# A change to a kernel

A Trainium2 kernel in raw Bass for eight cores. Each change is traced through the code before it is run; then its result is given, and at the end why.

## The inputs

From the reference program:

~~~python
D_MODEL = 1024
BATCH = 4
SEQ = 4096
DEPTH = 2
PLE_DIM = 256
POOL_WINDOWS = (2, 4, 8, 16)
N_POOL_GROUPS = 4
POOL_WIDTH = D_MODEL
POOL_GROUP_DIM = POOL_WIDTH // N_POOL_GROUPS
SGU_WIDTH = D_MODEL
SGU_CHUNK = 128
SGU_GROUPS = 8
SGU_GROUP_DIM = SGU_WIDTH // SGU_GROUPS
N_BRANCH = 2
IN_WIDTH = POOL_WIDTH + 2 * SGU_WIDTH + N_BRANCH * D_MODEL
D_FF = 4 * D_MODEL
EPS = 1e-6
kernel_name = "hybrid_pool_sgu_gated_block"
def setup_inputs(seed: int = 0) -> dict:
    key = jax.random.key(seed)
    ks = jax.random.split(key, 24)
    def nrm(k, shape, scale):
        return jax.random.normal(k, shape, jnp.float32) * scale
    def gain(k, shape):
        return 1.0 + 0.05 * jax.random.normal(k, shape, jnp.float32)
    L, D = DEPTH, D_MODEL
    return {
        "x": nrm(ks[0], (BATCH, SEQ, D), 1.0),
        "p": nrm(ks[1], (DEPTH, BATCH, SEQ, PLE_DIM), 1.0),
        "pre_mix_g": gain(ks[2], (L, D)),
        "w_in": nrm(ks[3], (L, D, IN_WIDTH), D ** -0.5),
        "b_in": nrm(ks[4], (L, IN_WIDTH), 0.02),
        "pool_w": nrm(ks[5], (L, N_POOL_GROUPS, POOL_GROUP_DIM, POOL_GROUP_DIM), POOL_GROUP_DIM ** -0.5),
        "pool_scale": gain(ks[6], (L, POOL_WIDTH)),
        "sgu_ln_g": gain(ks[7], (L, SGU_WIDTH)),
        "sgu_ln_b": nrm(ks[8], (L, SGU_WIDTH), 0.02),
        "sgu_w_s": nrm(ks[9], (L, SGU_GROUPS, SGU_CHUNK, SGU_CHUNK), SGU_CHUNK ** -0.5),
        "sgu_b_s": 1.0 + 0.1 * jax.random.normal(ks[10], (L, SGU_GROUPS, SGU_CHUNK), jnp.float32),
        "w_pa": nrm(ks[11], (L, POOL_WIDTH, D), POOL_WIDTH ** -0.5),
        "w_pb": nrm(ks[12], (L, SGU_WIDTH, D), SGU_WIDTH ** -0.5),
        "w_o": nrm(ks[13], (L, D, D), D ** -0.5),
        "post_mix_g": gain(ks[14], (L, D)),
        "pre_ffn_g": gain(ks[15], (L, D)),
        "w_ff1": nrm(ks[16], (L, D, D_FF), D ** -0.5),
        "w_ff2": nrm(ks[17], (L, D_FF, D), D_FF ** -0.5),
        "post_ffn_g": gain(ks[18], (L, D)),
        "w_ple_gate": nrm(ks[19], (L, D, D), D ** -0.5),
        "w_ple_proj": nrm(ks[20], (L, PLE_DIM, D), PLE_DIM ** -0.5),
        "post_ple_g": gain(ks[21], (L, D)),
    }
~~~

## The kernel

This version passes the check below. Parts that the changes do not touch are left out, as marked.

~~~python
import numpy as np
import concourse.bass as bass
import concourse.mybir as mybir
from contextlib import ExitStack
from concourse.bass_utils import run_bass_kernel_spmd
F32 = mybir.dt.float32
BF16 = mybir.dt.bfloat16
AF = mybir.ActivationFunctionType
ALU = mybir.AluOpType
D = 1024
L = 2
NCORES = 8
OWN = 2048
HALO = 128
NTOK = OWN + HALO
TT = 512
NTILE = 4
OWN0 = 32
COLS = OWN0 + TT
EPS = 1e-6
NBLK = 36
NCONST = L * 96 + 128 + 80
NWBUF = 4
BLK = 4096
SHORT_POOLW, SHORT_PROJ = 10, 34
V_PREMIX, V_POSTMIX, V_PREFFN, V_POSTFFN, V_POSTPLE, V_PSCALE, V_LNG, V_LNB = range(8)
# ... lines 27 to 33 left out
NS_COL = 0.417
# ... lines 35 to 40 left out
class Op:
    __slots__ = ("i", "eng", "fns", "ns", "deps", "sem", "inc", "table", "nominal", "late", "tok", "users",
                 "left", "ready", "end", "due")
    def __init__(self, i, eng, fns, ns, deps, sem, inc, table, nominal, late):
        self.i, self.eng, self.fns, self.ns, self.deps = i, eng, fns, ns, deps
# ... lines 46 to 52 left out
class Prog:
    ENG = ("pe", "act", "dve", "pool", "sp")
# ... lines 55 to 61 left out
    def add_sem(self, key, handle):
        self.semh[key] = handle
    def _record(self, eng, fns, ns, reads, writes, sem, inc, table=None, late=0.0):
# ... lines 65 to 72 left out
        op = Op(len(self.ops), eng, fns, ns, deps, sem, inc, table, self.clock, late)
# ... lines 74 to 83 left out
    def op(self, eng, ns, fn, reads=(), writes=(), table=None, late=0.0):
        return self._record(eng, [fn], ns, reads, writes, eng, 1, table, late)
    def group(self, fns, ns, reads=(), writes=()):
        return self._record("pe", fns, ns, reads, writes, "pe", 1)
    def dma(self, eng, sem, fn, ns, reads=(), writes=()):
        return self._record(eng, [fn], ns, reads, writes, sem, 16)
# ... lines 90 to 107 left out
    def _backward(self):
# ... lines 109 to 119 left out
        while n:
            best = None
            for k in self.ENG:
                if k in self.FREE:
                    ps = pools[k]
# ... lines 125 to 173 left out
    def _forward(self):
# ... lines 175 to 191 left out
        while left:
            best = None
            for k in self.ENG:
                if k in self.FREE:
                    ps = pools[k]
# ... lines 197 to 199 left out
                    pick, key = None, None
                    for o in ps:
# ... lines 202 to 206 left out
                        if key is None or (x, o.i) < key:
                            pick, key = o, (x, o.i)
# ... lines 209 to 253 left out
    def build(self, final_eng, final):
# ... lines 255 to 260 left out
        for k in self.ENG:
            seen = {}
            q = self.q[k]
            for o in order[k]:
# ... lines 265 to 267 left out
                q.append(lambda e, fn=o.fns[-1], s=s, n=o.inc: fn(e).then_inc(s, n))
            if k == final_eng:
                self._waits(k, final, seen, q)
    def _waits(self, k, deps, seen, q):
        need = {}
        for d in deps:
            key, val = d.tok
# ... lines 275 to 278 left out
            if need.get(key, 0) < val:
                need[key] = val
        for key, val in need.items():
            seen[key] = val
            s = self.semh[key]
            q.append(lambda e, s=s, val=val: e.wait_ge(s, val))
def R(n, const=False):
    return [Res(const) for _ in range(n)]
def act_ns(n, psum, ptrs=0):
    return (136.0 if psum else 190.0) + 0.833 * n + 93.0 * ptrs
def dve_ns(n, psum, rate=1.0):
    return (115.0 if psum else 185.0) + 1.042 * n / rate
def build_nc():
    nc = bass.Bass("TRN2", target_bir_lowering=False)
    xT = nc.dram_tensor("xT", [128, 8, NTOK], F32, kind="ExternalInput").ap()
    pT = nc.dram_tensor("pT", [L, 128, 2, NTOK], F32, kind="ExternalInput").ap()
    wst = nc.dram_tensor("wst", [L, NBLK, 128, BLK], F32, kind="ExternalInput").ap()
    cpack_d = nc.dram_tensor("cpack", [128, NCONST], F32, kind="ExternalInput").ap()
    bvrow_d = nc.dram_tensor("bvrow", [2, L * 1024], F32, kind="ExternalInput").ap()
# ... lines 298 to 303 stand in the diff
            return es.enter_context(nc.sbuf_tensor(name, shape, dt))
        WB = sb("WB", [128, NWBUF, BLK], BF16)
        BF = sb("BF", [128, 1024], F32)
        WSB = sb("WSB", [128, 1024], BF16)
        VB2 = sb("VB2", [2, L * 1024], BF16)
        CPACK = sb("CPACK", [128, NCONST], F32)
        CV = CPACK[:, 0:L * 64]
        BIN = CPACK[:, L * 64:L * 96]
        CM = CPACK[:, L * 96:L * 96 + 128]
        PC = CPACK[:, L * 96 + 128:NCONST]
        ONEB = sb("ONEB", [128, 128], BF16)
# ... lines 315 to 317 left out
        TMP = sb("TMP", [128, 3, 528], F32)
        S1 = sb("S1", [128, COLS], F32)
        S2 = sb("S2", [128, COLS], F32)
        ZH = sb("ZH", [128, L, 8, 16], F32)
        T16 = sb("T16", [128, 16], F32)
        ST = sb("ST", [128, 2, 2, 6], F32)
        MVA = sb("MVA", [128, 2, 5, 2], F32)
# ... lines 325 to 331 stand in the diff
        rZH = [R(8) for _ in range(L)]
        rC, rOne = Res(), Res()
        rRSTD, rNMR = Res(), Res()
        class Stream:
            def __init__(self, s):
                self.s = s
                n = "AB"[s]
                self.xoff = 16 if s == 0 else 32
                self.X = sb("X" + n, [128, 8, COLS - self.xoff], F32)
                self.rX = R(8)
                self.off, self.U, self.rU, self.cb = [], [], [], []
                for i in range(7):
                    off = (0 if i in (0, 6) else 16) if s == 0 else 32
                    self.off.append(off)
                    self.rU.append(R(8))
                    self.cb.append((COLS - off) * 2)
                both = sb("U56" + n, [128, 8 * (2 * COLS - self.off[5] - self.off[6])], BF16)
                w5 = 8 * (COLS - self.off[5])
# ... lines 350 to 363 left out
                for key in ("x", "o", "p", "e0", "e1"):
                    P.add_sem(key + n, es.enter_context(nc.semaphore("s_" + key + n)))
            def u(self, i, c, a, b):
                w = COLS - self.off[i]
                o = self.off[i]
                return self.U[i][:, c * w + a - o: c * w + b - o]
# ... lines 370 to 385 left out
            def x(self, c, a, b):
                return self.X[:, c, a - self.xoff: b - self.xoff]
            def rb(self, a, b):
                return self.RB[:, a - self.xoff: b - self.xoff]
        SA, SB = Stream(0), Stream(1)
# ... lines 391 to 394 left out
        psn = [0]
        def banks(n):
            b = psn[0]
            if b + n > 8:
                b = 0
            psn[0] = (b + n) % 8
            return list(range(b, b + n))
# ... lines 402 to 406 left out
        def blocks(a, b):
            n = b - a
            if n <= 512:
                return [(a, n)]
            h = n // 2
            return [(a, h), (a + h, h)]
        def ps(bks, cbl):
            w = cbl[0][1]
            if len(bks) == 1:
                return PS[:, bks[0], 0:w]
# ... lines 417 to 431 stand in the diff
        def w_take(n):
            i = wstate["cons"]
            wstate["cons"] += n
            return [(i + j) % NWBUF for j in range(n)]
        def cv(l, vi, c):
            col = (l * 8 + vi) * 8 + c
            return CV[:, col:col + 1]
        def load_first():
            for d in range(4):
                P.dma("sp" if d % 2 == 0 else "act", "f%d" % d, lambda e, d=d: e.dma_start(
                    out=SA.X[:, 2 * d:2 * d + 2, :], in_=xT[:, 2 * d:2 * d + 2, HALO - 16:HALO + TT]), 2000.0,
                    writes=SA.rX[2 * d:2 * d + 2])
                if d == 0:
                    P.dma("act", "cst", lambda e: e.dma_start(out=CPACK[:], in_=cpack_d), 700.0, writes=[rC])
# ... lines 446 to 448 left out
            w_issue(SA.rX)
# ... lines 450 to 452 left out
        def load_x(S, t):
            a = OWN0 if t else 16
            c0 = HALO + t * TT - (OWN0 - a)
# ... lines 456 to 465 left out
        rC.const = rOne.const = True
# ... lines 467 to 472 left out
        NTH = SA.flat(1, 4224, 1024, BF16)
        rNTH = SA.rr(1, 4224, 6272)
        VTH = SA.flat(4, 4224, 1024)
        rVTH = SA.rr(4, 4224, 8320)
        def load_x_early(S, t):
            c0 = HALO + t * TT
# ... lines 479 to 497 left out
        def sgu_setup2(l):
            wsf, rwsf = rw[0]
            for hh in range(2):
                bk = banks(1)
                P.group([lambda e, bk=bk, hh=hh: e.matmul(
                    PS[:, bk[0], :], ONEF[:], wsf[:, hh * 512:(hh + 1) * 512], start=True, stop=True)],
                    4 * 512 * NS_COL, reads=[rOne] + rwsf, writes=[rPS[bk[0]]])
                for h4 in range(4):
                    h = hh * 4 + h4
                    sl = slice(h * 128, (h + 1) * 128)
                    P.op("dve", dve_ns(128, True), lambda e, bk=bk, h4=h4, sl=sl, h=h: e.scalar_tensor_tensor(
                        out=BF[:, sl], in0=PS[:, bk[0], h4 * 128:(h4 + 1) * 128], scalar=cv(l, V_LNB, h),
                        in1=BF[:, sl], op0=ALU.mult, op1=ALU.add),
                        reads=[rPS[bk[0]], rC, rBF], writes=[rBF])
        def bias_setup():
            v = SB.flat(2, 0, 2048)[0:2, :]
            vh = SB.flat(3, 0, 2048, BF16)[0:2, :]
            vf = SB.flat(4, 0, 2048)[0:2, :]
            r2, r3, r4 = SB.rU[2], SB.rU[3], SB.rU[4]
            P.dma("sp", "bv", lambda e: e.dma_start(out=v, in_=bvrow_d), 300.0, writes=r2)
            P.op("dve", 1200.0, lambda e: e.tensor_copy(out=vh, in_=v), reads=r2, writes=r3)
            P.op("dve", 1200.0, lambda e: e.tensor_copy(out=vf, in_=vh), reads=r3, writes=r4)
            P.op("dve", 2300.0, lambda e: e.scalar_tensor_tensor(
# ... lines 521 to 531 stand in the diff
        def rsqrt_of(dst, rdst, bks, cbl):
            n = sum(w for _, w in cbl)
            P.op("act", act_ns(n, True, 1), lambda e: e.activation(
                out=sv(dst, cbl), in_=ps(bks, cbl), func=AF.Ln, bias=EPSC[:, 0:1], scale=1.0 / D),
                reads=[rPS[bk] for bk in bks] + [rOne], writes=[rdst], table="ln")
            P.op("act", act_ns(n, False), lambda e: e.activation(out=dst, in_=dst, func=AF.Exp, scale=-0.5),
                 reads=[rdst], writes=[rdst], table="ln")
        class Pass:
            def __init__(self, S, st, l):
                self.S, self.l = S, l
                self.t = 2 * st + S.s
                self.halo = self.t == 0
                self.zr = ((0 if l == 0 else 16) if self.halo else OWN0, COLS)
                self.r = (16 if (self.halo and l == 0) else OWN0, COLS)
                self.cbs = blocks(*self.r)
                self.zcbs = blocks(*self.zr)
                self.n = self.r[1] - self.r[0]
                self.early = st > 0 and l == 0
                self.last = l == L - 1
            def sq(self, dc, a, b):
# ... lines 552 to 557 stand in the diff
                return self.S.x(dc, a, b), [self.S.rX[dc]]
            def premix_squares(self):
                a, b = (16, COLS) if self.halo else (OWN0, COLS)
                for dc in range(8):
                    xi, rx = self.xin(dc, a, b)
                    P.op("act", act_ns(b - a, False), lambda e, dc=dc, xi=xi: e.activation(
                        out=self.sq(dc, a, b), in_=xi, func=AF.Square), reads=rx, writes=self.rsq(dc))
            def premix_norm(self):
                S, l = self.S, self.l
                a, b = (16, COLS) if self.halo else (OWN0, COLS)
                cbl = blocks(a, b)
                bks = tail_ones(self.sq, self.rsq, cbl)
                rsqrt_of(S.rb(a, b), S.rRB, bks, cbl)
                for dc in range(8):
                    xi, rx = self.xin(dc, a, b)
                    P.op("dve", dve_ns(b - a, False), lambda e, dc=dc, xi=xi: e.scalar_tensor_tensor(
                        out=S.u(0, dc, a, b), in0=xi, scalar=cv(l, V_PREMIX, dc), in1=S.rb(a, b),
                        op0=ALU.mult, op1=ALU.mult), reads=rx + [S.rRB, rC], writes=[S.rU[0][dc]])
# ... lines 576 to 592 left out
            def fm(self, b, rhs, rrhs, nk, evac, cbl=None, fis=range(4), kstride=512, kouter=False, perk=False,
                   after=None):
                cbl = cbl or self.cbs
                n = sum(w for _, w in cbl)
                fis = list(fis)
                def mm(bk, k, fi, c0, w):
                    return lambda e: e.matmul(PS[:, bk, 0:w], WB[:, b, k * kstride + fi * 128: k * kstride + (fi + 1) * 128],
                                              rhs(k, c0, c0 + w), start=(k == 0), stop=(k == nk - 1))
                if kouter:
                    per = 4 // len(cbl)
                    for s0 in range(0, len(fis), per):
                        sub = fis[s0:s0 + per]
                        bkm = {fi: banks(len(cbl)) for fi in sub}
                        allb = [rPS[bk] for fi in sub for bk in bkm[fi]]
                        for k in range(nk):
                            fns = [mm(bkm[fi][ci], k, fi, c0, w) for fi in sub for ci, (c0, w) in enumerate(cbl)]
                            P.group(fns, n * len(sub) * NS_COL, reads=[rW[b]] + rrhs(k), writes=allb)
                            if k % 2 and k < nk - 1:
                                yield
                        for fi in sub:
                            evac(fi, bkm[fi])
                        yield
                    return
                for idx, fi in enumerate(fis):
                    bks = banks(len(cbl))
                    wr = [rPS[bk] for bk in bks]
                    step = 1 if (perk and idx == 0) else 8
                    for k0 in range(0, nk, step):
                        ks = range(k0, k0 + step)
                        fns = [mm(bks[ci], k, fi, c0, w) for k in ks for ci, (c0, w) in enumerate(cbl)]
                        P.group(fns, n * step * NS_COL, reads=[rW[b]] + [r for k in ks for r in rrhs(k)], writes=wr)
                        if k0 + step < nk and (k0 + step) % 8 == 0:
                            yield
                    evac(fi, bks)
                    if after is not None:
                        after(fi)
                    yield
            def h(self, k, a, b):
                return self.S.u(0, k, a, b)
            def rh(self, k):
                return [self.S.rU[0][k]]
            def z_half(self, b, half):
                S = self.S
                def evac(fi, bks):
# ... lines 637 to 690 left out
            def v_stage(self, bs):
                S, l = self.S, self.l
                for c in self.chunks():
                    for half in range(2):
# ... lines 695 to 705 left out
                        fns = [lambda e, k=k, lhs=lhs, b=b, bk=bk: e.matmul(
# ... lines 707 to 723 left out
            def v_normed(self):
                S = self.S
                for c in self.chunks():
                    if c < 0:
                        src, rs, dst, rd = VTH, rVTH, NTH, rNTH
                    else:
                        src, rs = self.vt(c)
# ... lines 731 to 734 left out
            def in_half(self, b, unit, func, table, bcol, half, after=None):
                S, l = self.S, self.l
                x0, x1 = self.r
                def evac(fi, bks):
# ... lines 739 to 750 left out
            def gb_half(self, b, half):
                return self.in_half(b, 5, AF.Sigmoid, "sigmoid", 24, half,
                                    after=lambda fi: self.sgu_head(half * 4 + fi))
            def sgu_gate(self, h, src, rs, a, b):
# ... lines 755 to 764 left out
                P.op("dve", dve_ns(n, True), lambda e: e.scalar_tensor_tensor(
                    out=out, in0=in0, scalar=cv(l, V_LNG, h), in1=in1, op0=ALU.mult, op1=ALU.add),
                    reads=rs + [rC, rBF], writes=[rTMP[tb]])
                P.op("dve", dve_ns(n, False), lambda e: e.tensor_tensor(
                    out=S.u(3, h, a, b), in0=TMP[:, tb, 0:n], in1=S.u(3, h, a, b), op=ALU.mult),
                    reads=[rTMP[tb], S.rU[3][h]], writes=[S.rU[3][h]])
            def sgu_halo(self):
                bk = banks(1)[0]
                fns = [lambda e, h=h: e.matmul(
                    PS[:, bk, h * 16:(h + 1) * 16], NTH[:, h * 128:(h + 1) * 128],
                    WSB[:, h * 128 + 112:(h + 1) * 128], start=True, stop=True) for h in range(8)]
                P.group(fns, 600.0, reads=rNTH + [rWSB], writes=[rPS[bk]])
                for h in range(8):
                    self.sgu_gate(h, PS[:, bk, h * 16:(h + 1) * 16], [rPS[bk]], 16, 32)
            def sgu_head(self, h):
                S = self.S
                bk = banks(1)[0]
                fns = [lambda e, c=c: e.matmul(
                    PS[:, bk, c * 128:(c + 1) * 128], S.flat(2, c * 2048 + h * 256, 128, BF16),
# ... lines 784 to 817 stand in the diff
                def evac(fi, bks):
                    oc = half * 4 + fi
                    ga = sv(S.u(4, oc, a, b), self.cbs)
# ... lines 821 to 827 stand in the diff
                a, b = self.r
                def evac(fi, bks):
                    oc = half * 4 + fi
                    gb = S.u(5, oc, a, b)
                    P.op("dve", dve_ns(self.n, True), lambda e: e.tensor_tensor(
                        out=sv(gb, self.cbs), in0=ps(bks, self.cbs), in1=sv(gb, self.cbs), op=ALU.mult),
                        reads=[rPS[bk] for bk in bks] + [S.rU[5][oc]], writes=[S.rU[5][oc]])
                    P.op("dve", dve_ns(self.n, False, 2), lambda e: e.tensor_tensor(
                        out=gb, in0=gb, in1=S.u(4, oc, a, b), op=ALU.add),
                        reads=[S.rU[5][oc], S.rU[4][oc]], writes=[S.rU[5][oc]])
                yield from self.fm(blk, lambda k, c0, c1: S.u(3, k, c0, c1), lambda k: [S.rU[3][k]], 8, evac,
                                   perk=(half == 0))
                w_done(S)
            def evac_O(self, units, oc, bks, vi):
                S, l = self.S, self.l
# ... lines 843 to 851 stand in the diff
                        reads=rp + [rC], writes=ro)
                else:
                    P.op("dve", dve_ns(self.n, True), lambda e: e.tensor_scalar(
                        out=sv(o, self.cbs), in0=ps(bks, self.cbs), scalar1=cv(l, vi, oc), scalar2=None, op0=ALU.mult),
                        reads=rp + [rC], writes=ro)
            def o_half(self, blk, half):
                S = self.S
                yield from self.fm(blk, lambda k, c0, c1: S.u(5, k, c0, c1), lambda k: [S.rU[5][k]], 8,
# ... lines 860 to 869 stand in the diff
                a, b = self.r
                n = self.n
                for d0 in range(0, 8, 2):
                    o, ro = S.f(units, d0, a, b, 2)
                    P.op("dve", dve_ns(2 * n, False), lambda e, o=o: e.tensor_tensor(
                        out=o, in0=o, in1=S.rb(a, b).unsqueeze(1).broadcast_to([128, 2, n]), op=ALU.mult),
                        reads=ro + [S.rRB], writes=ro)
                    if vi is None:
                        xv = S.X[:, d0:d0 + 2, a - S.xoff: b - S.xoff]
                        P.op("dve", dve_ns(2 * n, False), lambda e, o=o, xv=xv: e.tensor_tensor(
                            out=xv, in0=xv, in1=o, op=ALU.add), reads=ro + S.rX[d0:d0 + 2], writes=S.rX[d0:d0 + 2])
                    for dc in (d0, d0 + 1):
                        if vi is not None:
                            o1, ro1 = S.f(units, dc, a, b)
                            P.op("dve", dve_ns(n, False), lambda e, dc=dc, o1=o1: e.scalar_tensor_tensor(
                                out=S.x(dc, a, b), in0=o1, scalar=cv(l, vi, dc), in1=S.x(dc, a, b),
                                op0=ALU.mult, op1=ALU.add), reads=ro1 + [S.rX[dc], rC], writes=[S.rX[dc]])
                        if hunit is not None:
                            if hvi is not None:
                                P.op("act", act_ns(n, False, 1), lambda e, dc=dc: e.activation(
                                    out=S.u(hunit, dc, a, b), in_=S.x(dc, a, b), func=AF.Identity, scale=cv(l, hvi, dc)),
                                    reads=[S.rX[dc], rC], writes=[S.rU[hunit][dc]])
                            else:
                                P.op("act", act_ns(n, False), lambda e, dc=dc: e.activation(
# ... lines 894 to 900 stand in the diff
            def ff1_block(self, blk, j):
                S = self.S
                a, b = self.r
                def evac(fi, bks):
                    u, c = self.acts(j * 4 + fi)
                    tb = tmp()
                    t = TMP[:, tb, 0:self.n]
                    rp = [rPS[bk] for bk in bks]
                    P.op("act", act_ns(self.n, True), lambda e: e.activation(
                        out=sv(t, self.cbs), in_=ps(bks, self.cbs), func=AF.Relu), reads=rp, writes=[rTMP[tb]])
                    P.op("dve", dve_ns(self.n, True), lambda e: e.tensor_tensor(
                        out=sv(S.u(u, c, a, b), self.cbs), in0=ps(bks, self.cbs), in1=sv(t, self.cbs), op=ALU.mult),
                        reads=rp + [rTMP[tb]], writes=[S.rU[u][c]])
                yield from self.fm(blk, self.h, self.rh, 8, evac, kouter=(j == 0))
                w_done(S)
            def ffn_eps(self):
# ... lines 917 to 928 stand in the diff
                    op0=ALU.mult, op1=ALU.add), reads=rp, writes=[S.rRB])
                P.op("dve", dve_ns(self.n, False), lambda e: e.scalar_tensor_tensor(
                    out=S.rb(a, b), in0=S.rb(a, b), scalar=EPS, in1=S.rb(a, b), op0=ALU.mult, op1=ALU.mult),
                    reads=[S.rRB], writes=[S.rRB])
            def ff2_block(self, blk, j):
                S = self.S
                def rhs(k, c0, c1):
                    u, c = self.acts(k)
                    return S.u(u, c, c0, c1)
                def rrhs(k):
                    u, c = self.acts(k)
                    return [S.rU[u][c]]
                yield from self.fm(blk, rhs, rrhs, 32, lambda fi, bks: self.evac_O((6, 0), j, bks, V_POSTFFN),
                                   fis=[0], kstride=128)
                w_done(S)
# ... lines 944 to 950 stand in the diff
                    op0=ALU.mult, op1=ALU.add), reads=[rPS[bk] for bk in bks] + [S.rRB], writes=[S.rRB])
                for fn, sc in ((AF.Ln, 1.0), (AF.Exp, -0.5)):
                    P.op("act", act_ns(self.n, False), lambda e, fn=fn, sc=sc: e.activation(
                        out=rb_, in_=rb_, func=fn, scale=sc), reads=[S.rRB], writes=[S.rRB], table="ln")
                self.residual((6, 0), hunit=2)
            def load_p(self):
                S = self.S
                a, b = self.r
                c0 = HALO + self.t * TT - (OWN0 - a)
                P.dma("pool", "pA" if S.s == 0 else "pB", lambda e: e.dma_start(
                    out=S.PB[:, :, 0:self.n], in_=pT[self.l, :, :, c0:c0 + self.n]), 1500.0, writes=[S.rPB])
            def ple_stage(self, bs):
                S = self.S
                a, b = self.r
                bp = bs[1]
                for half in range(2):
                    gate = {}
                    def evac(fi, bks, half=half, gate=gate):
# ... lines 969 to 974 left out
                    def after(fi, half=half, gate=gate):
                        oc = half * 4 + fi
# ... lines 977 to 979 left out
                        rp = [rPS[bk] for bk in bks]
                        fns = [lambda e, bk=bk, kc=kc, c0=c0, w=w: e.matmul(
# ... lines 982 to 989 left out
                        P.op("act", act_ns(self.n, False), lambda e: e.activation(
                            out=self.sq(oc, a, b), in_=o, func=AF.Square), reads=ro, writes=self.rsq(oc))
                    if half == 0:
                        yield from self.ple_first(bs[0], evac, after)
                        w_done(S)
                    else:
                        yield from self.fm(bs[2], lambda k, c0, c1: S.u(2, k, c0, c1), lambda k: [S.rU[2][k]], 8, evac,
                                           after=after)
                w_done(S, 2)
            def ple_first(self, blk, evac, after):
                S = self.S
                pend = []
                def ev(fi, bks):
                    pend.append((fi, bks))
                for _ in self.fm(blk, lambda k, c0, c1: S.u(2, k, c0, c1), lambda k: [S.rU[2][k]], 8, ev, kouter=True):
                    while pend:
                        fi, bks = pend.pop(0)
                        evac(fi, bks)
# ... lines 1008 to 1014 stand in the diff
                    t = self.t
                    for dc in range(8):
                        stores.append(P.dma("sp", "oA" if S.s == 0 else "oB", lambda e, dc=dc: e.dma_start(
                            out=outT[:, dc, t * TT:(t + 1) * TT], in_=S.x(dc, OWN0, COLS)), 900.0, reads=[S.rX[dc]]))
        stores = []
        def w_done(S, n=1):
            if S.s == 1:
                for _ in range(n):
                    w_issue()
        def run(gens, inserts=()):
            ins = sorted(inserts, key=lambda x: x[0])
            i = 0
            for gen in gens:
                for _ in gen:
                    while ins and ins[0][0] <= i:
                        ins.pop(0)[1]()
# ... lines 1031 to 1036 stand in the diff
                reads=SA.rMV + SB.rMV + [rOne], writes=[rRSTD], table="ln")
            P.op("act", 210.0, lambda e: e.activation(out=RSTD[:], in_=RSTD[:], func=AF.Exp, scale=-0.5),
                 reads=[rRSTD], writes=[rRSTD], table="ln")
            P.op("dve", 100.0, lambda e: e.scalar_tensor_tensor(
                out=NMR[:], in0=MVA[:, :, :, 0], scalar=-1.0, in1=RSTD[:], op0=ALU.mult, op1=ALU.mult),
                reads=SA.rMV + SB.rMV + [rRSTD], writes=[rNMR])
        P.op("dve", 60.0, lambda e: e.memset(MVA[:], 1.0), writes=SA.rMV + SB.rMV)
# ... lines 1044 to 1049 left out
        for st in range(NTILE // 2):
            for l in range(L):
                A, B = Pass(SA, st, l), Pass(SB, st, l)
                nxt = (st, 1) if l == 0 else ((st + 1, 0) if st + 1 < NTILE // 2 else None)
                def both(n, gens, ia=(), ib=()):
                    bs = w_take(n)
                    run(gens(A, bs), ia)
                    run(gens(B, bs), ib)
                if prev is None:
                    bs = w_take(3)
# ... lines 1060 to 1065 left out
                    run([B.u_half(bs[1], 1)])
                    run([A.z_half(bs[2], 0)])
                    sgu_setup2(l)
                    run([B.z_half(bs[2], 0)])
                else:
                    both(3, lambda T, w: [T.u_half(w[0], 0), T.u_half(w[1], 1), T.z_half(w[2], 0)],
                         [(0, prev.post_ple), (0, B.premix_squares), (9, B.premix_norm), (10, lambda: sgu_setup2(l))])
                if prev is not None and prev.last:
                    load_x(SB, B.t)
                bs = w_take(3)
                run([A.v_stage(bs), A.ga_half(bs[2], 0)])
                run([B.v_stage(bs)])
                v_norm()
                A.v_normed()
                B.v_normed()
                run([B.ga_half(bs[2], 0)])
# ... lines 1082 to 1089 stand in the diff
                     [(0, B.post_mix), (4, A.ffn_eps), (11, A.ffn_eps2)], [(4, B.ffn_eps)])
                A.load_p()
                B.load_p()
                both(3, lambda T, w: [T.ff1_block(w[j], 3 + j) for j in range(3)], [(1, B.ffn_eps2)])
                both(2, lambda T, w: [T.ff1_block(w[j], 6 + j) for j in range(2)])
                both(2, lambda T, w: [T.ff2_block(w[j], j) for j in range(2)])
                both(3, lambda T, w: [T.ff2_block(w[j], 2 + j) for j in range(3)])
                both(3, lambda T, w: [T.ff2_block(w[j], 5 + j) for j in range(3)], (), [(0, A.post_ffn)])
                bs = w_take(3)
                if nxt is not None and A.last:
                    load_x_early(SA, 2 * nxt[0])
                run([A.ple_stage(bs)], [(0, B.post_ffn)])
                if nxt is not None:
                    sgu_setup(nxt[1], SA, 2, 0)
                if nxt is not None and B.last:
                    load_x_early(SB, 2 * nxt[0] + 1)
                ins = [(0, A.post_ple)]
# ... lines 1107 to 1115 left out
        with nc.Block() as block:
            @block.tensor
            def _(e):
# ... lines 1119 to 1121 left out
            def _(e):
# ... lines 1123 to 1125 left out
            def _(e):
# ... lines 1127 to 1129 left out
            def _(e):
# ... lines 1131 to 1133 left out
            def _(e):
                for f in P.q["sp"]:
                    f(e)
    return nc
def _fm8(v):
    return np.ascontiguousarray(v.reshape(8, 128).T)
def _blk_k512(W, col0):
    K = W.shape[0]
    return W[:, col0:col0 + 512].reshape(K // 128, 128, 512).transpose(1, 0, 2).reshape(128, -1)
def _build_wstream(inp):
    ws = np.zeros((L, NBLK, 128, BLK), np.float32)
    for l in range(L):
        w_in = inp["w_in"][l]
# ... lines 1147 to 1153 stand in the diff
        for j in range(8):
            ws[l, 17 + j] = _blk_k512(inp["w_ff1"][l], j * 512)
        w2 = inp["w_ff2"][l]
        for j in range(8):
            ws[l, 25 + j] = w2[:, j * 128:(j + 1) * 128].reshape(32, 128, 128).transpose(1, 0, 2).reshape(128, BLK)
        for half in range(2):
            ws[l, 33 + 2 * half] = _blk_k512(inp["w_ple_gate"][l], half * 512)
        ws[l, SHORT_PROJ, :, :2048] = inp["w_ple_proj"][l].reshape(2, 128, 1024).transpose(1, 0, 2).reshape(128, 2048)
    return ws
_NC_CACHE = {}
def make_in_maps(inp):
    x, p = inp["x"], inp["p"]
    B, S, _ = x.shape
    wst = _build_wstream(inp)
    cvec = np.zeros((128, L * 64), np.float32)
    names = ["pre_mix_g", "post_mix_g", "pre_ffn_g", "post_ffn_g", "post_ple_g", "pool_scale", "sgu_ln_g", "sgu_ln_b"]
    for l in range(L):
# ... lines 1171 to 1176 left out
        for gi, c0 in enumerate((0, 1024, 3072, 4096)):
# ... lines 1178 to 1185 left out
        b, half = c // 2, c % 2
# ... lines 1187 to 1206 left out
def kernel(**inputs):
    inp = {k: np.asarray(v, dtype=np.float32) for k, v in inputs.items()}
    B, S, _ = inp["x"].shape
# ... lines 1210 to 1216 left out
        b, half = c // 2, c % 2
# ... lines 1218 to 1220 left out
~~~

## The check

Each version is built for the chip and then run in the instruction-level simulator with its race detector on. The run must end, and the outputs must be finite and agree with the reference within bounds. A version can fail by a data race, a semaphore race, a deadlock, NaN or inf, wrong values, a read of memory that it has not written, or a refusal by the build. The simulator fills memory that was never written with NaN and refuses most reads of bytes that still belong to an earlier tile.

## Change 1, to the kernel above

~~~diff
--- before.py
+++ after.py
@@ -298,6 +298,7 @@
     wsT_d = nc.dram_tensor("wsT", [128, L * 1024], F32, kind="ExternalInput").ap()
     bsbc_d = nc.dram_tensor("bsbc", [128, L * 1024], F32, kind="ExternalInput").ap()
     outT = nc.dram_tensor("outT", [128, 8, OWN], F32, kind="ExternalOutput").ap()
+    wfold = nc.dram_tensor("wfold", [L, 2, 128, BLK], BF16, kind="Internal").ap()
     P = Prog()
     with ExitStack() as es:
         def sb(name, shape, dt):
@@ -325,7 +326,7 @@
         RSTD = sb("RSTD", [128, 2, 5], F32)
         NMR = sb("NMR", [128, 2, 5], F32)
         PS = es.enter_context(nc.psum_tensor("PS", [128, 8, 512], F32))
-        for key in Prog.ENG + ("cst", "bv", "ws", "bs", "xh", "f0", "f1", "f2", "f3") + tuple("w%d" % i for i in range(NWBUF)):
+        for key in Prog.ENG + ("cst", "fo00", "fo01", "fo10", "fo11", "bv", "ws", "bs", "xh", "f0", "f1", "f2", "f3") + tuple("w%d" % i for i in range(NWBUF)):
             P.add_sem(key, es.enter_context(nc.semaphore("s_" + key)))
         rW, rPS, rTMP, rST = R(NWBUF), R(8), R(3), R(2)
         rBF, rWSB, rVB2, rS1, rS2, rT16 = (Res() for _ in range(6))
@@ -417,15 +418,24 @@
             return PS[:, bks[0]:bks[0] + 2, 0:w]
         def sv(ap, cbl):
             return ap if len(cbl) == 1 else ap.rearrange("p (b w) -> p b w", b=2)
-        stream = [(l, j) for _ in range(NTILE // 2) for l in range(L) for j in range(NBLK)]
+        stream = [(st, l, j) for st in range(NTILE // 2) for l in range(L) for j in range(NBLK)
+                  if st == 0 or j != SHORT_POOLW]
+        rFD = [R(2) for _ in range(L)]
+        rFB = [R(4), R(4)]
         wstate = {"issued": 0, "cons": 0}
         def w_issue(behind=()):
             i = wstate["issued"]
             if i >= len(stream):
                 return
-            l, j = stream[i]
+            st, l, j = stream[i]
             b = i % NWBUF
             n = 2048 if j in SHORT_BLKS else BLK
+            if st > 0 and j in (SHORT_POOLW + 1, SHORT_POOLW + 2):
+                h = j - SHORT_POOLW - 1
+                P.dma("pool", "w%d" % b, lambda e: e.dma_start(out=WB[:, b, :], in_=wfold[l, h]), 0.9 * n,
+                      reads=list(behind) + [rFD[l][h]], writes=[rW[b]])
+                wstate["issued"] += 1
+                return
             P.dma("pool", "w%d" % b,
                   lambda e: e.dma_start(out=WB[:, b, 0:n], in_=wst[l, j, :, 0:n]), 1.6 * n, reads=list(behind), writes=[rW[b]])
             wstate["issued"] += 1
@@ -521,11 +531,11 @@
                 out=VB2[:], in0=vf, scalar=PC[0:2, 65:66], in1=v, op0=ALU.mult, op1=ALU.add),
                 reads=r2 + r4 + [rC], writes=[rVB2])
             rVB2.const = True
-        def tail_ones(sq, rsq, cbl):
+        def tail_ones(sq, rsq, cbl, nc=8):
             bks = banks(len(cbl))
-            for dc in range(8):
+            for dc in range(nc):
                 fns = [lambda e, bk=bk, dc=dc, c0=c0, w=w: e.matmul(
-                    PS[:, bk, 0:w], ONEB[:], sq(dc, c0, c0 + w), start=(dc == 0), stop=(dc == 7))
+                    PS[:, bk, 0:w], ONEB[:], sq(dc, c0, c0 + w), start=(dc == 0), stop=(dc == nc - 1))
                     for bk, (c0, w) in zip(bks, cbl)]
                 P.group(fns, sum(w for _, w in cbl) * NS_COL, reads=[rOne] + rsq(dc), writes=[rPS[bk] for bk in bks])
             return bks
@@ -552,6 +562,18 @@
                 return self.S.u(1, dc, a, b)
             def rsq(self, dc):
                 return [self.S.rU[1][dc]]
+            def square(self, dc, a, b, src, reads, psum, cbl, rp=()):
+                S = self.S
+                two = S.U[1].bitcast(F32).rearrange("p (c t) -> p c t", c=4)
+                t = [two[:, 2 + i, a - S.off[1]: b - S.off[1]] for i in range(2)]
+                rt = [S.rU[1][4 + 2 * i: 6 + 2 * i] for i in range(2)]
+                i = dc % 2
+                P.op("act", act_ns(b - a, psum), lambda e: e.activation(out=sv(t[i], cbl), in_=src, func=AF.Square),
+                     reads=reads, writes=rt[i] + list(rp))
+                if i:
+                    P.op("dve", dve_ns(b - a, False), lambda e: e.tensor_tensor(
+                        out=self.sq(dc // 2, a, b), in0=t[0], in1=t[1], op=ALU.add),
+                        reads=rt[0] + rt[1], writes=self.rsq(dc // 2))
             def xin(self, dc, a, b):
                 if self.early:
                     return self.S.f((5, 6), dc, a, b)
@@ -784,34 +806,6 @@
                     WSB[:, h * 128:(h + 1) * 128], start=True, stop=True) for c in range(4)]
                 P.group(fns, 512 * NS_COL, reads=S.rU[2] + [rWSB], writes=[rPS[bk]])
                 self.sgu_gate(h, PS[:, bk, 0:512], [rPS[bk]], OWN0, COLS)
-            def pm_stage(self, b4):
-                S, l = self.S, self.l
-                a, b = self.r
-                for gi in range(8):
-                    g, dh = gi // 2, gi % 2
-                    bks = banks(len(self.cbs))
-                    fns = []
-                    for cc in range(2):
-                        for bk, (c0, w) in zip(bks, self.cbs):
-                            o0 = (g * 2 + cc) * 256 + dh * 128
-                            fns.append(lambda e, bk=bk, o0=o0, g=g, cc=cc, c0=c0, w=w: e.matmul(
-                                PS[:, bk, 0:w], WB[:, b4, o0:o0 + 128], S.u(1, 2 * g + cc, c0, c0 + w),
-                                start=(cc == 0), stop=(cc == 1)))
-                    P.group(fns, 2 * self.n * NS_COL, reads=[rW[b4], S.rU[1][2 * g], S.rU[1][2 * g + 1]],
-                            writes=[rPS[bk] for bk in bks])
-                    rp = [rPS[bk] for bk in bks]
-                    out = sv(S.u(0, gi, a, b), self.cbs)
-                    if gi % 2 == 0:
-                        P.op("dve", dve_ns(self.n, True), lambda e, bks=bks, gi=gi, out=out: e.tensor_scalar(
-                            out=out, in0=ps(bks, self.cbs), scalar1=cv(l, V_PSCALE, gi), scalar2=None, op0=ALU.mult),
-                            reads=rp + [rC], writes=[S.rU[0][gi]])
-                    else:
-                        P.op("act", act_ns(self.n, True, 1), lambda e, bks=bks, gi=gi, out=out: e.activation(
-                            out=out, in_=ps(bks, self.cbs), func=AF.Identity, scale=cv(l, V_PSCALE, gi)),
-                            reads=rp + [rC], writes=[S.rU[0][gi]])
-                    if gi % 4 == 3:
-                        yield
-                w_done(S)
             def pa_half(self, blk, half):
                 S = self.S
                 a, b = self.r
@@ -821,7 +815,8 @@
                     P.op("dve", dve_ns(self.n, True), lambda e: e.tensor_tensor(
                         out=ga, in0=ps(bks, self.cbs), in1=ga, op=ALU.mult),
                         reads=[rPS[bk] for bk in bks] + [S.rU[4][oc]], writes=[S.rU[4][oc]])
-                yield from self.fm(blk, self.h, self.rh, 8, evac, perk=(half == 0))
+                yield from self.fm(blk, lambda k, c0, c1: S.u(1, k, c0, c1),
+                                   lambda k: [S.rU[1][k], rFB[half][k // 2]], 8, evac, perk=(half == 0))
                 w_done(S)
             def pb_half(self, blk, half):
                 S = self.S
@@ -843,9 +838,7 @@
                 a, b = self.r
                 rp = [rPS[bk] for bk in bks]
                 o, ro = S.f(units, oc, a, b)
-                P.op("act", act_ns(self.n, True), lambda e: e.activation(
-                    out=sv(self.sq(oc, a, b), self.cbs), in_=ps(bks, self.cbs), func=AF.Square),
-                    reads=rp, writes=self.rsq(oc) + rp)
+                self.square(oc, a, b, ps(bks, self.cbs), rp, True, self.cbs, rp)
                 if oc % 2:
                     P.op("act", act_ns(self.n, True, 1), lambda e: e.activation(
                         out=sv(o, self.cbs), in_=ps(bks, self.cbs), func=AF.Identity, scale=cv(l, vi, oc)),
@@ -860,10 +853,10 @@
                                    lambda fi, bks: self.evac_O((2, 3), half * 4 + fi, bks, V_POSTMIX),
                                    kouter=(half == 0))
                 w_done(S)
-            def norm(self):
+            def norm(self, nc):
                 S = self.S
                 a, b = self.r
-                bks = tail_ones(self.sq, self.rsq, self.cbs)
+                bks = tail_ones(self.sq, self.rsq, self.cbs, nc)
                 rsqrt_of(S.rb(a, b), S.rRB, bks, self.cbs)
             def residual(self, units, vi=None, hunit=None, hvi=None):
                 S, l = self.S, self.l
@@ -894,7 +887,7 @@
                                     out=S.u(hunit, dc, a, b), in_=S.x(dc, a, b), func=AF.Copy),
                                     reads=[S.rX[dc]], writes=[S.rU[hunit][dc]])
             def post_mix(self):
-                self.norm()
+                self.norm(4)
                 self.residual((2, 3), hunit=0, hvi=V_PREFFN)
             def acts(self, k):
                 return 2 + k // 8, k % 8
@@ -917,12 +910,11 @@
                 S = self.S
                 a, b = self.r
                 for dc in range(8):
-                    P.op("act", act_ns(self.n, False), lambda e, dc=dc: e.activation(
-                        out=self.sq(dc, a, b), in_=S.x(dc, a, b), func=AF.Square), reads=[S.rX[dc]], writes=self.rsq(dc))
+                    self.square(dc, a, b, S.x(dc, a, b), [S.rX[dc]], False, blocks(a, a + 1))
             def ffn_eps2(self):
                 S = self.S
                 a, b = self.r
-                bks = tail_ones(self.sq, self.rsq, self.cbs)
+                bks = tail_ones(self.sq, self.rsq, self.cbs, 4)
                 rp = [rPS[bk] for bk in bks]
                 P.op("dve", dve_ns(self.n, True), lambda e: e.tensor_scalar(
                     out=sv(S.rb(a, b), self.cbs), in0=ps(bks, self.cbs), scalar1=1.0 / D, scalar2=EPS,
@@ -944,7 +936,7 @@
             def post_ffn(self):
                 S = self.S
                 a, b = self.r
-                bks = tail_ones(self.sq, self.rsq, self.cbs)
+                bks = tail_ones(self.sq, self.rsq, self.cbs, 4)
                 rb_ = S.rb(a, b)
                 P.op("dve", dve_ns(self.n, True), lambda e: e.scalar_tensor_tensor(
                     out=sv(rb_, self.cbs), in0=ps(bks, self.cbs), scalar=1.0 / D, in1=sv(rb_, self.cbs),
@@ -1008,7 +1000,7 @@
                         after(fi)
                     yield
             def post_ple(self):
-                self.norm()
+                self.norm(8)
                 self.residual((3, 4), vi=V_POSTPLE)
                 if self.last:
                     S = self.S
@@ -1031,6 +1023,33 @@
                     i += 1
             for _, fn in ins:
                 fn()
+        def fold(l, bp, bs):
+            for i in range(8):
+                w = WB[:, bp, i * 256:(i + 1) * 256]
+                P.op("dve", dve_ns(256, False, 2), lambda e, w=w, i=i: e.tensor_scalar(
+                    out=w, in0=w, scalar1=cv(l, V_PSCALE, i), scalar2=None, op0=ALU.mult),
+                    reads=[rW[bp], rC], writes=[rW[bp]])
+            for half in range(2):
+                b = bs[half]
+                for g in range(4):
+                    bk = banks(2) if psn[0] < 7 else banks(2)
+                    for cc in range(2):
+                        fns = [lambda e, dc=dc, cc=cc, g=g, b=b, bk=bk: e.matmul(
+                            PS[:, bk[cc], :], WB[:, bp, (g * 2 + dc) * 256 + cc * 128:(g * 2 + dc) * 256 + cc * 128 + 128],
+                            WB[:, b, (g * 2 + dc) * 512:(g * 2 + dc + 1) * 512], start=(dc == 0), stop=(dc == 1))
+                            for dc in range(2)]
+                        P.group(fns, 2 * 512 * NS_COL, reads=[rW[bp], rW[b], rFB[half][g]], writes=[rPS[bk[cc]]])
+                    for cc in range(2):
+                        k = g * 2 + cc
+                        out = WB[:, b, k * 512:(k + 1) * 512]
+                        if cc:
+                            P.op("act", act_ns(512, True), lambda e, out=out, bk=bk: e.activation(
+                                out=out, in_=PS[:, bk[1], :], func=AF.Copy), reads=[rPS[bk[1]]], writes=[rFB[half][g]])
+                        else:
+                            P.op("dve", dve_ns(512, True), lambda e, out=out, bk=bk: e.tensor_copy(
+                                out=out, in_=PS[:, bk[0], :]), reads=[rPS[bk[0]]], writes=[rFB[half][g]])
+                P.dma("sp", "fo%d%d" % (l, half), lambda e, half=half, b=b: e.dma_start(out=wfold[l, half], in_=WB[:, b, :]), 4000.0,
+                      reads=rFB[half] + [rW[b]], writes=[rFD[l][half]])
         def v_norm():
             P.op("act", 300.0, lambda e: e.activation(
                 out=RSTD[:], in_=MVA[:, :, :, 1], func=AF.Ln, bias=EPSC[:, 0:1], scale=1.0),
@@ -1082,8 +1101,21 @@
                 if st == 0 and l == 0:
                     A.sgu_halo()
                 both(3, lambda T, w: [T.z_half(w[0], 1), T.ga_half(w[1], 1), T.gb_half(w[2], 0)])
-                both(3, lambda T, w: [T.gb_half(w[0], 1), T.pm_stage(w[1]), T.pa_half(w[2], 0)])
-                both(2, lambda T, w: [T.pa_half(w[0], 1), T.pb_half(w[1], 0)])
+                if st == 0:
+                    bs = w_take(4)
+                    run([A.gb_half(bs[0], 1)])
+                    fold(l, bs[1], bs[2:])
+                    run([B.gb_half(bs[0], 1)])
+                    w_done(B.S)
+                    bs = bs[2:]
+                else:
+                    bs = w_take(1)
+                    run([A.gb_half(bs[0], 1)])
+                    run([B.gb_half(bs[0], 1)])
+                    bs = w_take(2)
+                run([A.pa_half(bs[0], 0), A.pa_half(bs[1], 1)])
+                run([B.pa_half(bs[0], 0), B.pa_half(bs[1], 1)])
+                both(1, lambda T, w: [T.pb_half(w[0], 0)])
                 both(3, lambda T, w: [T.pb_half(w[0], 1), T.o_half(w[1], 0), T.o_half(w[2], 1)],
                      (), [(0, A.post_mix)])
                 both(3, lambda T, w: [T.ff1_block(w[j], j) for j in range(3)],
@@ -1147,7 +1179,7 @@
         order = [1024, 1536, 0, 2048, 2560, 3072, 512, 3584, 4096, 4608]
         for j, c0 in enumerate(order):
             ws[l, j] = _blk_k512(w_in, c0)
-        ws[l, SHORT_POOLW, :, :2048] = inp["pool_w"][l].reshape(4, 2, 128, 256).transpose(2, 0, 1, 3).reshape(128, 2048)
+        ws[l, SHORT_POOLW, :, :2048] = inp["pool_w"][l].transpose(0, 2, 1).reshape(4, 2, 128, 256).transpose(2, 0, 1, 3).reshape(128, 2048)
         for i, name in enumerate(("w_pa", "w_pb", "w_o")):
             for half in range(2):
                 ws[l, 11 + 2 * i + half] = _blk_k512(inp[name][l], half * 512)
~~~

### Trace

1. Hunks in order.
   - `wfold`: internal DRAM, bf16, [2, 2, 128, 4096]. Four new semaphores, `fo00` to `fo11`.
   - `stream`: gains `st`, and block 10 is dropped when st is 1. New `rFD` and `rFB`.
   - `w_issue`: in st 1 it loads blocks 11 and 12 from `wfold`.
   - `tail_ones` and `norm`: take a chunk count.
   - `square`: fp32 squares in U1 chunks 4 to 7, pair sums in chunks 0 to 3.
   - `pm_stage` is removed, and `pa_half` reads U1 instead of U0.
   - `evac_O` and `ffn_eps` use `square`; their norms use four chunks.
   - `fold`: PE, DVE, ACT and an SP store; the main loop takes blocks in new counts.
   - Host packing of `pool_w` is transposed.

2. Algebra of the fold. The packing turns pool_w[g, d, e] into [g, e, d], so column (g*2+ec)*256+d on partition p holds pool_w[g, d, ec*128+p]. The DVE multiplies slice i by `cv(l, V_PSCALE, i)`, the scale of channel e = i*128+p, which is the partition's own channel. With dc the e-chunk, the matmul gives out[m, n] = sum over e of pool_w[g, cc*128+m, e] * scale[e] * w_pa[e, n]. It lands in chunk k = g*2+cc, the rows for pooled channel k*128+m. The removed stage multiplied U1 chunk 2g+cc by pool_w, applied the scale with no bias or nonlinearity, and fed w_pa. Linear composition gives the same product; only the place of bf16 rounding moves.

3. Are all fold operands loaded? The pool block loads 2048 columns; the largest index is 7*256+128+128 = 2048. Each of the eight chunks of w_pa spans 512, to 4096. The output is 512 fp32 columns, one whole bank, with start at dc 0 and stop at dc 1. Nothing unloaded is read.

4. Does the in-place evacuation overwrite a weight still being read? For g = 0, both cc groups read chunks 0 and 1, and both are recorded before either evacuation. Each lists `rFB[half][g]` as a read. The DVE copy writes that resource, so it follows both groups; the ACT copy writes it afterwards and is ordered behind the DVE. For g = 3 only chunks 6 and 7 are involved. Other g values never touch these columns. The evacuations do not name `rW[b]`, but each follows a matmul that waited for the load.

5. Who waits for the folded bytes? `pa_half` names `rFB[half][k // 2]`, where k of 0, 4, 7 gives 0, 2, 3. Its last writer is the ACT copy, itself behind the DVE copy. The SP store names all four `rFB[half]` and `rW[b]`. The later reload of slot b writes `rW[b]`, so it follows the store and B's pa matmuls, which follow the copies. The dependency recorder's body is left out; the printed resources are enough if reads and writes are tracked in the usual way. In layer 1 the same `rFB` entries are written again, which only adds order.

6. Slot counting in st 0. The first three takes use blocks 0 to 8, and nine releases after four initial issues (the initial count is left out; four slots suggests four) make blocks 0 to 12 issued. `w_take(4)` then returns the slots of 9, 10, 11, 12: 1, 2, 3, 0, all distinct. B's gb_half releases one, issuing 13 into slot 1. The explicit `w_done(B.S)` issues 14 into slot 2, recorded after the fold's reads of `rW[bp]`. B's two pa halves issue 15 and 16. `both(1)` takes 13, the next take gets 14 to 16, then ff1 starts at 17. Layer 1 begins at 36, which is 0 mod 4, and repeats.

7. Slot counting in st 1. Indices 72 upward omit block 10, and takes of 1, 2, 1 match blocks 9, 11 and 12, 13. Each block has one release, so consumption and issue agree; the stream holds 72 + 70 entries and the issue stops at its end. Could `wfold` be read before it is written? The read names `rFD[l][h]`, written by the SP DMA with its own semaphore used once, so 16 means this store alone. The Trainium skill's DMA page says that the full 16 means that all data has landed. The load is bf16 to bf16 and covers all 4096 columns.

8. U1 now lives longer: is it overwritten before `pa_half` reads it? Between pooling and pa stand v, ga, z, gb and the halo gate; the printed hunks add no U1 write there. `evac_O` writes U1 only after pa, with rU[1] tracked on both sides. The range is `self.r`, the range that the removed stage read: from 16 for A's first pass, where off[1] is 16.

9. Geometry of `square`. For A a chunk is 528 bf16; the unit has 8*528 = 4224, viewed as four fp32 rows of 528. Row 2 covers chunks 4 and 5, row 3 chunks 6 and 7, exactly `rt`. For B the row is 512. The pair sum for dc = 7 goes to chunk 3, so the sums never meet the temporaries. The allocation of U1 and the object's `bitcast` are in left-out lines. The fp32 view is only 4-byte addressed, since row sizes are whole words.

10. Order inside `square`: dc 0 and dc 1 write different rows; the DVE add reads both, and dc 2 writes row 2 again behind that read. In ff2, j runs 0,1, then 2 to 4, then 5 to 7. The pair 4,5 is split by the other stream's blocks, but each stream owns its U1 and no U1 writer of this stream lies between. The bank hazard remains covered: the ACT square still lists `rp` as a write, so the later DVE or ACT read of that bank is ordered. For ffn_eps, `blocks(a, a + 1)` has one entry, so `sv` returns the flat view, matching S.x.

11. Are four-chunk sums used exactly where pairs were written? post_mix, ffn_eps2 and post_ffn use 4. ple and premix still write eight and use 8. The first matmul starts at dc 0 and the last stops at nc - 1. Shadowing `nc` in `tail_ones` and `norm` touches no use of the Bass object there.

12. Operand legality. DVE and ACT read PSUM and write SBUF bf16; the DVE add has two fp32 SBUF inputs starting at partition 0. PE takes bf16 on both sides. DMA touches only SBUF and DRAM. SBUF does not grow. Fold DVE reads bank bk[0] while ACT reads bk[1], two different banks; reuse is ordered by rPS.

13. Weighing. No fault followed from any step. The riskiest new access is the in-place overwrite of WB by copies that do not name `rW`; it is closed by the group's `reads=[rW[bp], rW[b], rFB[half][g]]` and by pa's `rFB[half][k // 2]`. What remains is the left-out recorder and the left-out type of `U[1]`. The forecast is a pass.

Verdict before the run: it passes the check (chance of passing: 85 in 100).

### Result

The version passed the check.

## Why change 1 passed

A near version failed with a semaphore race:

~~~text
SemaphoreRace: Pool (I-18831) waits for semaphore $106 s_fo >= 16, which can be met by SP (I-19237) (incremented it to 16) and also by SP (I-19240) (incremented it to 32): on hardware the wait may pass after either.
~~~

From that version to this one:

~~~diff
--- before.py
+++ after.py
@@ -327,5 +327,5 @@
         NMR = sb("NMR", [128, 2, 5], F32)
         PS = es.enter_context(nc.psum_tensor("PS", [128, 8, 512], F32))
-        for key in Prog.ENG + ("cst", "fo", "bv", "ws", "bs", "xh", "f0", "f1", "f2", "f3") + tuple("w%d" % i for i in range(NWBUF)):
+        for key in Prog.ENG + ("cst", "fo00", "fo01", "fo10", "fo11", "bv", "ws", "bs", "xh", "f0", "f1", "f2", "f3") + tuple("w%d" % i for i in range(NWBUF)):
             P.add_sem(key, es.enter_context(nc.semaphore("s_" + key)))
         rW, rPS, rTMP, rST = R(NWBUF), R(8), R(3), R(2)
@@ -1049,5 +1049,5 @@
                             P.op("dve", dve_ns(512, True), lambda e, out=out, bk=bk: e.tensor_copy(
                                 out=out, in_=PS[:, bk[0], :]), reads=[rPS[bk[0]]], writes=[rFB[half][g]])
-                P.dma("sp", "fo", lambda e, half=half, b=b: e.dma_start(out=wfold[l, half], in_=WB[:, b, :]), 4000.0,
+                P.dma("sp", "fo%d%d" % (l, half), lambda e, half=half, b=b: e.dma_start(out=wfold[l, half], in_=WB[:, b, :]), 4000.0,
                       reads=rFB[half] + [rW[b]], writes=[rFD[l][half]])
         def v_norm():
@@ -1106,6 +1106,6 @@
                     run([A.gb_half(bs[0], 1)])
                     fold(l, bs[1], bs[2:])
+                    run([B.gb_half(bs[0], 1)])
                     w_done(B.S)
-                    run([B.gb_half(bs[0], 1)])
                     bs = bs[2:]
                 else:
~~~

Folded weights leave the core as four SP stores into `wfold`, two per layer, and Pool reads each back in the second super-tile. That read-back could most easily have broken. `rFD[l][h]` makes the Pool load depend on the store's token, and `"fo%d%d" % (l, half)` gives each store its own semaphore, so `>= 16` can be met by one DMA only.

The near version put all four stores on `"fo"`. Its message says that Pool's wait for `s_fo >= 16` can be met by I-19237, which brings it to 16, and by I-19240, which brings it to 32. These are likely the two halves of one layer; the message does not say. The message says only that on hardware the wait may pass after either. The reason is on the Trainium skill's DMA page: a DMA's 16 is a sum of independent engine completions, so with two DMAs in flight on one semaphore a wait can pass before the first has fully landed. On a chip Pool could then reload the slot while the store still reads it (not run).

The diff also moves `w_done(B.S)` behind B's `gb_half`, which the message does not concern. By the count of step 6, the near version issued block 13 into slot 1 ahead of B's matmuls on block 9 in that slot, so B would have multiplied by the wrong weights (inferred; the run reported only the race).

Another risk, overwriting `w_pa` in place, is held by `reads=[rW[bp], rW[b], rFB[half][g]]` in the fold's groups and by `rFB[half][k // 2]` in `pa_half`.

The trace in hindsight. The forecast was right. Step 7 decided the reported fault: "its own semaphore used once" matches four keys for four stores, two layers by two halves. Step 6 covers the moved line: B's `gb_half` releases first, and the explicit `w_done(B.S)` comes after it. Recounted: 72 + 70 entries in the stream, slots 1, 2, 3, 0 for blocks 9 to 12, and rows of 528 and 512 all hold. Step 5 rested on the left-out recorder, step 6 on the left-out initial issue count and the release inside `gb_half`, step 9 on the left-out allocation of U1; step 8 leaned on left-out pooling lines. The pass settles these for the simulator only.

To carry over. When a change stores results to DRAM by several DMAs and reads them back later on another queue, check that each store whose landing is waited for separately has its own semaphore, or that every later store on a shared one is ordered after the wait or after the increments that the wait counts, since a shared count can otherwise be filled by a later store.
